# A change to a kernel

A Trainium2 kernel in Tile. Each change is traced through the code before it is run; then its result is given, and at the end why.

## The inputs

From the reference program:

~~~python
D_MODEL = 2048
BATCH = 1
SEQ = 256
DEPTH = 1
A_HEADS = 16
A_HEAD_DIM = 64
A_KV_GROUPS = 4
A_REP = A_HEADS // A_KV_GROUPS
A_WIDTH = A_HEADS * A_HEAD_DIM
A_KV_WIDTH = A_KV_GROUPS * A_HEAD_DIM
CMP_BLOCK = 32
CMP_STRIDE = 16
CMP_HIDDEN = 4 * A_HEAD_DIM
SEL_BLOCK = 64
SEL_TOPK = 16
SEL_QCHUNK = 32
WIN_SIZE = 512
FORCE_BONUS = 1.0e4
B_HEADS = 8
B_HEAD_DIM = 128
B_WIDTH = B_HEADS * B_HEAD_DIM
DILATION_PATTERNS = ((128, 1), (512, 4), (2048, 16))
BAND_BLOCK = 128
ROPE_THETA = 500000.0
ROPE_FRACTION = 4
EPS = 1e-6
NEG = -1e30
IN_SIZES = (A_WIDTH,) + (A_KV_WIDTH,) * 6 + (A_HEADS * 3, A_WIDTH) + (B_WIDTH,) * 4 + (D_MODEL, D_MODEL)
N_IN = sum(IN_SIZES)
IN_SPLITS = [int(s) for s in np.cumsum(IN_SIZES)[:-1]]
F32 = jnp.float32
CHUNK = 64
Q_BLOCK = 128
SSM_WIDTH = 1024
SSM_GROUP = 16
SSM_GROUPS = SSM_WIDTH // SSM_GROUP
SSM_STATE = 64
ATTN_WIDTH = 1024
N_HEADS = 8
HEAD_DIM = ATTN_WIDTH // N_HEADS // 2
V_DIM = 2 * HEAD_DIM
N_BUCKETS = 32
def setup_inputs(seed=0):
    out = dict(first_inputs(seed))
    for name, value in second_inputs(seed + 1).items():
        if name != "x":
            out[name + "_2"] = value
    return out
def setup_inputs(seed=0):
    import zlib
    import numpy as np
    out = dict(_drawn_inputs(seed))
    spreads = {}
    factors = {'b_ada': 3.169,
     'g_pre': 3.841,
     'g_post': 4.865,
     'pe_ck': 8.0,
     'pe_cv': 27.7,
     'norm1_w_2': 14.364,
     'lam_re_2': 64.0,
     'lam_im_2': 43.176,
     'log_step_2': 45.416,
     'ssm_b_re_2': 58.216,
     'ssm_b_im_2': 59.792,
     'ssm_c_re_2': 59.568,
     'ssm_c_im_2': 59.992,
     'b_glu_2': 35.889,
     'q_norm_w_2': 8.0,
     'k_norm_w_2': 8.0,
     'lambda_q1_2': 61.837,
     'lambda_k1_2': 26.921,
     'subln_w_2': 21.984,
     'norm2_w_2': 4.529,
     'lambda_q2_2': 8.0,
     'lambda_k2_2': 8.0}
    for name, (base, spread) in spreads.items():
        noise = np.random.default_rng([zlib.crc32(name.encode()), seed]).standard_normal(out[name].shape)
        drawn = base * np.exp(spread * noise) if base else spread * noise
        out[name] = __import__('jax').numpy.asarray(drawn.astype(out[name].dtype))
    for name, factor in factors.items():
        out[name] = (out[name] * factor).astype(out[name].dtype)
    return out
~~~

## The kernel

This version passes the check below. Parts that the changes do not touch are left out, as marked.

~~~python
import math
from contextlib import ExitStack
import numpy as np
import concourse.bass as bass
import concourse.tile as tile
from concourse import mybir
from concourse._compat import with_exitstack
F = mybir.dt.float32
R = mybir.dt.float32r
BF = mybir.dt.bfloat16
I32 = mybir.dt.int32
AF = mybir.ActivationFunctionType
ALU = mybir.AluOpType
AX = mybir.AxisListType
P = 128
S = 256
D = 2048
NEG = -1e30
TWO_PI = 2.0 * math.pi
MAGIC = 12582912.0
GELU_C = math.sqrt(2.0 / math.pi)
SUB, ADD, MUL, MAX = ALU.subtract, ALU.add, ALU.mult, ALU.max
def _pi_parts():
    parts, rest = [], np.longdouble("6.283185307179586476925286766559005768")
    for bits in (8, 9, 10):
        e = math.floor(math.log2(float(rest)))
        q = np.longdouble(2.0) ** (e - bits + 1)
        c = np.floor(rest / q) * q
        parts.append(float(c))
        rest = rest - c
    parts.append(float(np.float32(rest)))
    return parts
PI_PARTS = _pi_parts()
class K:
    def __init__(self, ctx, tc, a, out, dbg=None):
        self.tc, self.nc, self.a, self.out, self.dbg = tc, tc.nc, a, out, dbg
        self.lanes = [], []
        ec = ctx.enter_context
        self.cst = ec(tc.tile_pool(name="cst", bufs=1))
        self.wp = ec(tc.tile_pool(name="wp", bufs=1))
        self.io = ec(tc.tile_pool(name="io", bufs=1))
        self.sm = ec(tc.tile_pool(name="sm", bufs=4))
        self.ps = ec(tc.tile_pool(name="ps", bufs=1, space=bass.MemoryType.PSUM))
        self.dr = ec(tc.tile_pool(name="dr", bufs=1, space=bass.MemoryType.DRAM))
    def step(self):
        for lane in self.lanes:
            if lane:
                lane[0][2] += lane[0][1]
            while lane and lane[0][2] > 0:
                try:
                    lane[0][2] -= next(lane[0][0])
                except StopIteration:
                    lane.pop(0)
    def drain(self, lane=None):
        for q in self.lanes if lane is None else self.lanes[lane:lane + 1]:
            while q:
                for _ in q.pop(0)[0]:
                    pass
    def later(self, gen, rate, lane=0):
        self.lanes[lane].append([gen, rate, 0.0])
    def d(self, name, ap):
        if self.dbg is not None and name in self.dbg:
            self.nc.sync.dma_start(self.dbg[name], ap)
    def acc(self):
        return self.ps.tile([P, 512], F, tag="acc", name="acc", bufs=4)
    def pS(self):
        return self.ps.tile([P, 512], F, tag="pS", name="pS", bufs=2)
    def pT(self):
        return self.ps.tile([P, 512], F, tag="pT", name="pT", bufs=2)
    def ev(self, shape=(P, 512), dtype=F):
        return self.io.tile(list(shape), dtype, tag="ev", name="ev", bufs=3)
    def bv(self, shape=(P, 512), dtype=F):
        return self.io.tile(list(shape), dtype, tag="bv", name="bv", bufs=3)
    def small(self, n, name="small", shape=None):
        return self.sm.tile(shape or [P, n], F, tag=f"sm{n}", name=name, bufs=6)
    def split(self, n=2):
        wh = self.wp.tile([P, 2, 512], R, tag="wh", name="wh", bufs=3)
        wl = self.wp.tile([P, 2, 512], R, tag="wl", name="wl", bufs=3)
        return wh, wl
    def w32(self):
        return self.wp.tile([P, 4, 512], F, tag="w32", name="w32", bufs=3)
    def mm3(self, acc, xh, xl, wh, wl, start, stop):
        mm = self.nc.tensor.matmul
        mm(acc, xh, wh, start=start, stop=False)
        mm(acc, xh, wl, start=False, stop=False)
        mm(acc, xl, wh, start=False, stop=stop)
    def wunit(self, w, g, u):
        nc = self.nc
        w32 = self.w32()
        nc.sync.dma_start(w32, w[g, u])
        for h in range(2):
            wh, wl = self.split()
            src = w32[:, 2 * h:2 * h + 2, :]
            nc.scalar.copy(wh, src)
            nc.vector.tensor_tensor(wl, src, wh.bitcast(F), op=SUB)
            for kk in range(2):
                yield 4 * u + 2 * h + kk, wh[:, kk, :], wl[:, kk, :]
            self.step()
    def gemm(self, x, w, g, evac, units=None, k0=0, bank=None):
        xh, xl = x
        units = units if units is not None else range(w.shape[1])
        bank = bank or self.acc
        accs = [bank(), bank()]
        last = 4 * units[-1] + 3
        first = 4 * units[0]
        for u in units:
            for k, wh, wl in self.wunit(w, g, u):
                for t in range(2):
                    c = slice(t * P, t * P + P)
                    self.mm3(accs[t], xh[:, k - k0, c], xl[:, k - k0, c], wh, wl, k == first, k == last)
        for t in range(2):
            evac(t, accs[t])
# ... lines 113 to 115 left out
        accs = [self.acc(), self.acc()]
# ... lines 117 to 128 left out
    def transpose(self, dst, src, rows=P):
        self.nc.tensor.transpose(dst, src, self.ident[:rows, :rows])
    def t4(self, src):
        p = self.pT()
        for i in range(4):
            self.transpose(p[:, i * P:i * P + P], src[:, i * P:i * P + P])
        return p
    def hilo(self, h, l, src, scale=1.0):
        nc = self.nc
        if scale == 1.0:
            nc.scalar.copy(h, src)
            nc.vector.tensor_tensor(l, src, h.bitcast(F), op=SUB)
        else:
            nc.scalar.activation(h, src, AF.Copy, scale=scale)
            nc.vector.scalar_tensor_tensor(l, src, scale, h.bitcast(F), op0=MUL, op1=SUB)
    def rsqrt(self, out, ss, n, eps):
        w = ss.shape[-1]
        m = self.small(w, "ms", list(ss.shape))
        self.nc.vector.tensor_scalar(m, ss, 1.0 / n, eps, op0=MUL, op1=ADD)
        self.nc.gpsimd.tensor_tensor(out, m, self.mhalf[:, :w], op=ALU.pow)
    def sincos(self, sin, cos, ang, shape):
        nc, sm = self.nc, self.sm
        k = sm.tile(shape, F, tag="sck", name="sck", bufs=1)
        r = sm.tile(shape, F, tag="scr", name="scr", bufs=1)
# ... lines 153 to 164 left out
    def rope(self, x, cc, ss, half):
        nc = self.nc
        sh = list(x.shape)
        n = sh[1]
        t = self.sm.tile([P, n, 2 * half], F, tag="ropet", name="ropet", bufs=2)
        u = self.sm.tile([P, n, 2 * half], F, tag="ropeu", name="ropeu", bufs=2)
        b = [P, n, 2 * half]
        h = [P, n, half]
        nc.vector.tensor_tensor(t, x[:, :, :2 * half], cc.to_broadcast(b), op=MUL)
        nc.vector.tensor_tensor(u[:, :, :half], x[:, :, half:2 * half], ss[:, :, :half].to_broadcast(h), op=MUL)
        nc.vector.tensor_tensor(u[:, :, half:], x[:, :, :half], ss[:, :, half:].to_broadcast(h), op=MUL)
        nc.vector.tensor_tensor(x[:, :, :2 * half], t, u, op=ADD)
    def rope_tables(self, ang, n, half, name):
        nc = self.nc
        sn = self.sm.tile([P, n, half], F, tag=name + "sn", name="sn", bufs=1)
        cc = self.cst.tile([P, n, 2 * half], F, name=name + "cc")
        ss = self.cst.tile([P, n, 2 * half], F, name=name + "ss")
        self.sincos(sn, cc[:, :, :half], ang, [P, n, half])
        nc.vector.tensor_copy(cc[:, :, half:], cc[:, :, :half])
        nc.vector.tensor_scalar(ss[:, :, :half], sn, -1.0, None, op0=MUL)
        nc.vector.tensor_copy(ss[:, :, half:], sn)
        return cc, ss
    def consts(self):
# ... lines 188 to 192 left out
        self.ident = c.tile([P, P], F, name="ident")
        ld(self.ident, a["c_ident"])
        self.ccol = c.tile([P, 16], F, name="ccol")
        ld(self.ccol, a["c_cols"])
        self.vec = c.tile([P, 6, 16], F, name="vec")
        ld(self.vec, a["vecs"])
        self.ones = c.tile([P, P], F, name="ones")
        nc.vector.memset(self.ones, 1.0)
        self.mhalf = c.tile([P, 16], F, name="mhalf")
        nc.vector.memset(self.mhalf, -0.5)
    def tables(self, m):
        nc, a, c = self.nc, self.a, self.cst
        ld = nc.scalar.dma_start
        posi = c.tile([P, 3], I32, name="posi")
        ld(posi, a["pos"])
        inv = c.tile([P, 24], F, name="inv")
        ld(inv, a["c_inv"])
        cm = c.tile([P, 2, 2, 32], F, name="cmask")
        ld(cm, a["c_cmp"])
        self.cmask = cm
        rm = c.tile([P, 10], F, name="rmask")
        ld(rm, a["c_rows"])
        self.rmask = rm
        self.pe = c.tile([P, 2, 16], F, name="pe")
        ld(self.pe, a["pe"])
        self.identb = c.tile([P, P], BF, name="identb")
# ... lines 219 to 221 left out
        self.cnt = m.tile([P, S], F, name="cnt")
        nc.scalar.dma_start(self.cnt, a["c_cnt"])
        self.maska = m.tile([P, 2, P], BF, name="maska")
        nc.vector.tensor_copy(self.maska[:, 0, :], mb[:, :P])
        nc.vector.tensor_copy(self.maska[:, 1, :], mb[:, :P])
        self.maskb = m.tile([P, S], BF, name="maskb")
        nc.vector.tensor_copy(self.maskb, mb[:, P:384])
        posf = c.tile([P, 3], F, name="posf")
        nc.vector.tensor_copy(posf, posi)
        anga = c.tile([P, 3, 8], F, name="anga")
        angb = c.tile([P, 2, 16], F, name="angb")
# ... lines 233 to 236 left out
        self.ra = self.rope_tables(anga, 3, 8, "ra")
        self.rb = self.rope_tables(angb, 2, 16, "rb")
    def first(self):
        with ExitStack() as ctx:
            self._first(ctx)
    def _first(self, ctx):
        tc, nc, a = self.tc, self.nc, self.a
        m = ctx.enter_context(tc.tile_pool(name="b1", bufs=1))
        H = self.io.tile([P, 16, S], R, tag="H", name="hH")
        L = self.io.tile([P, 16, S], R, tag="L", name="hL")
        x = (H, L)
        crow = m.tile([1, D], F, tag="S9", name="crow")
        nc.sync.dma_start(crow, a["c_row"])
        ab = m.tile([P, 2, 4, 512], F, tag="S23", name="ab")
        ab = [ab[:, 0], ab[:, 1], m.tile([P, 4, 512], F, tag="S6", name="ab2")]
        nc.sync.dma_start(ab[0], a["w_ada_ss"][0, 0])
        xT = m.tile([P, 16, S], F, tag="S8", name="xT")
        for i in range(4):
            nc.sync.dma_start(xT[:, 4 * i:4 * i + 4, :], a["xT"][:, 4 * i:4 * i + 4, :])
        cb = m.tile([P, 4, 512], F, tag="S0", name="cb")
        for q in range(4):
            pc = self.pT()
            nc.tensor.matmul(pc, self.ones[:1, :], crow[:, q * 512:q * 512 + 512], start=True, stop=True)
            nc.scalar.copy(cb[:, q, :], pc)
        sq = m.tile([P, 2, 4, S], F, tag="S1", name="sq")
        for i in range(4):
            nc.scalar.activation(sq[:, min(i, 1)], xT[:, 4 * i:4 * i + 4, :], AF.Square)
            if i:
                nc.vector.tensor_tensor(sq[:, 0], sq[:, 0], sq[:, 1], op=ADD)
        sq = sq[:, 0]
        for w in (2, 1):
            nc.vector.tensor_tensor(sq[:, :w, :], sq[:, :w, :], sq[:, w:2 * w, :], op=ADD)
        pr = self.pT()
        for t in range(2):
            nc.tensor.matmul(pr[:, t:t + 1], sq[:, 0, t * P:t * P + P], self.ones[:, :1], start=True, stop=True)
        r = self.small(2, "r0")
        self.rsqrt(r, pr[:, :2], D, 1e-6)
        prb = self.pT()
        for t in range(2):
            dg = self.ev([P, P])
            nc.vector.tensor_scalar(dg, self.ident, r[:, t:t + 1], None, op0=MUL)
            nc.tensor.matmul(prb[:, t * P:t * P + P], self.ones, dg, start=True, stop=True)
        rb = m.tile([P, S], F, name="rbc")
        nc.scalar.copy(rb, prb[:, :S])
        b1 = self.cst.tile([P, 16], F, name="b1")
        nc.vector.tensor_scalar(b1, self.vec[:, 1, :], 1.0, None, op0=ADD)
        accs = [self.acc() for _ in range(4)] + [self.pS() for _ in range(2)]
        gs = m.tile([P, 16, 2], F, name="gs")
        parts = {}
        for tag, pool, gg in (("S1", m, (0, 1)), ("X", self.io, (2, 3)), ("S9", m, (4, 5))):
            pt = pool.tile([P, 2, 2, 512], F, tag=tag, name="part" + tag)
            for i, g in enumerate(gg):
                parts[g] = pt[:, i]
        def piece(g, units, add):
            pend = [self.pT(), self.pT()]
            lo, hi = 4 * units[0], 4 * units[-1] + 3
            for u in units:
                for k, wh, wl in self.wunit(a["w_in"], g, u):
                    for t in range(2):
                        c = slice(t * P, t * P + P)
                        self.mm3(pend[t], H[:, k, c], L[:, k, c], wh, wl, k == lo, k == hi)
            for t in range(2):
                if add:
                    nc.vector.tensor_tensor(parts[g][:, t, :], pend[t], parts[g][:, t, :], op=ADD)
                else:
                    nc.scalar.copy(parts[g][:, t, :], pend[t])
        pieces = {3: [(0, [0], 0)], 4: [(1, [0], 0)], 5: [(2, [0], 0)], 7: [(0, [1], 1), (1, [1], 1)],
                  8: [(2, [1], 1), (3, [0, 1], 0)], 9: [(4, [0, 1], 0)], 10: [(5, [0, 1], 0)],
                  11: [(0, [2], 1), (1, [2], 1)], 12: [(2, [2], 1), (3, [2], 1)], 13: [(4, [2], 1), (5, [2], 1)]}
        for j in range(16):
            for s in range(2):
                w = ab[(2 * j + s) % 3]
                if j or s:
                    nc.sync.dma_start(w, a["w_ada_ss"][j, s])
                pa = self.small(2, "pa")
                for q in range(2):
                    e = m.tile([P, 2, 512], F, tag="junk", name="junk")
                    nc.vector.scalar_tensor_tensor(e, w[:, 2 * q:2 * q + 2, :], 1.0, cb[:, 2 * q:2 * q + 2, :],
                                                   op0=MUL, op1=MUL, accum_out=pa[:, q:q + 1])
                if s == 0:
                    nc.vector.scalar_tensor_tensor(gs[:, j, 1:2], pa[:, 0:1], pa[:, 1:2], self.vec[:, 0, j:j + 1],
                                                   op0=ADD, op1=ADD)
                else:
                    nc.vector.scalar_tensor_tensor(gs[:, j, 0:1], pa[:, 0:1], pa[:, 1:2], b1[:, j:j + 1],
                                                   op0=ADD, op1=ADD)
                    nc.vector.tensor_tensor(gs[:, j, 0:1], gs[:, j, 0:1], self.vec[:, 2, j:j + 1], op=MUL)
            w = self.w32()
            nc.sync.dma_start(w[:, :3, :], a["w_in0"][j])
            halves = []
            for lo, n in ((0, 2), (2, 1)):
                wh, wl = self.split()
                nc.scalar.copy(wh[:, :n, :], w[:, lo:lo + n, :])
                nc.vector.tensor_tensor(wl[:, :n, :], w[:, lo:lo + n, :], wh[:, :n, :].bitcast(F), op=SUB)
                halves += [(wh[:, i, :], wl[:, i, :]) for i in range(n)]
            if j % 4 == 0:
                nc.vector.tensor_tensor(xT[:, j:j + 4, :], xT[:, j:j + 4, :],
                                        rb.unsqueeze(1).to_broadcast([P, 4, S]), op=MUL)
            xr = self.ev([P, S])
            nc.scalar.activation(xr, xT[:, j, :], AF.Identity, scale=gs[:, j, 0:1], bias=gs[:, j, 1:2])
            self.hilo(H[:, j, :], L[:, j, :], xr)
            for g in range(3):
                for t in range(2):
                    c = slice(t * P, t * P + P)
                    self.mm3(accs[2 * g + t], H[:, j, c], L[:, j, c], *halves[g], j == 0, j == 15)
            for p in pieces.get(j, ()):
                piece(*p)
        def second_half(g, evac):
            def ev(t, acc):
                nc.vector.tensor_tensor(parts[g][:, t, :], acc, parts[g][:, t, :], op=ADD)
                evac(t, parts[g][:, t, :])
            self.gemm(x, a["w_in"], g, ev, units=[3])
        self.tables(m)
        kc2 = m.tile([P, 2, 4, S], F, tag="S0", name="kc2")
        qk = m.tile([P, 2, 8, S], F, tag="S23", name="qk")
        qaT = qk[:, 0]
        kT = qk[:, 1].rearrange("p (g b) s -> p g b s", b=2)
        vA = m.tile([P, 2, 2, S], F, name="vA")
# ... lines 354 to 372 left out
        win = a["w_in"]
        def roped_T(dst, g, nh, tab, half):
            def evac(t, acc):
                e = self.ev()
                nc.scalar.copy(e, acc)
                self.rope(e.rearrange("p (h d) -> p h d", h=nh), tab[0][:, t:t + 1, :], tab[1][:, t:t + 1, :], half)
                p4 = self.t4(e)
                nc.vector.tensor_copy(dst[:, 4 * g:4 * g + 4, t * P:t * P + P], p4.rearrange("p (g q) -> p g q", g=4))
            return evac
        def ga_gates():
            wga = self.w32()
            nc.sync.dma_start(wga.rearrange("p a b -> p (a b)")[:, :768], a["w_ga"])
            wh, wl = self.split()
            src = wga.rearrange("p a b -> p (a b)")[:, :768]
            whv = wh.rearrange("p a b -> p (a b)")[:, :768]
            wlv = wl.rearrange("p a b -> p (a b)")[:, :768]
            nc.scalar.copy(whv, src)
            nc.vector.tensor_tensor(wlv, src, whv.bitcast(F), op=SUB)
            pg = self.pT()
            for k in range(16):
                c = slice(48 * k, 48 * k + 48)
                o = pg[:48, :S]
                nc.tensor.matmul(o, whv[:, c], H[:, k, :], start=k == 0, stop=False)
                nc.tensor.matmul(o, wlv[:, c], H[:, k, :], start=False, stop=False)
                nc.tensor.matmul(o, whv[:, c], L[:, k, :], start=False, stop=k == 15)
            gaT = m.tile([48, S], F, name="gaT")
            nc.scalar.copy(gaT, pg[:48, :S])
            pg2 = self.pT()
            for t in range(2):
                self.transpose(pg2[:, t * 64:t * 64 + 48], gaT[:, t * P:t * P + P], 48)
            gate = m.tile([P, 2, 48], F, name="gate")
            nc.scalar.activation(gate, pg2[:, :128].rearrange("p (t n) -> p t n", t=2)[:, :, :48], AF.Tanh, scale=0.5)
            nc.vector.tensor_scalar(gate, gate, 0.5, 0.5, op0=MUL, op1=ADD)
            return gate
        gacc = None
        def gate_row(gacc):
            for k in range(16):
# ... lines 410 to 412 left out
                for q in range(4):
                    c = slice(q * 512, q * 512 + 512)
                    if k == 0:
                        nc.vector.tensor_scalar(gacc[:, c], wv[:, c], self.ccol[:, k:k + 1], None, op0=MUL)
                    else:
                        nc.vector.scalar_tensor_tensor(gacc[:, c], wv[:, c], self.ccol[:, k:k + 1], gacc[:, c],
                                                       op0=MUL, op1=ADD)
                    yield 0.6
            for n in range(4):
                c = slice(n * 512, n * 512 + 512)
                pg = self.pT()
                nc.tensor.matmul(pg, self.ones, gacc[:, c], start=True, stop=True)
                bg = self.bv()
                nc.sync.dma_start(bg, a["b_gate"][:, c].to_broadcast([P, 512]))
                gp = self.bv()
                nc.sync.dma_start(gp, a["g_post"][:, c].to_broadcast([P, 512]))
                nc.vector.tensor_tensor(bg, pg, bg, op=ADD)
                nc.vector.tensor_tensor(gacc[:, c], bg, gp, op=MUL)
                yield 1.2
        for g in range(2):
            second_half(g, roped_T(qaT, g, 8, self.ra, 8))
        gate = ga_gates()
        box = {}
        self.later(self.compress(m, kc2, box), 1.0)
        def silu_T(dst, g):
            def evac(t, acc):
                th = self.ev()
                nc.scalar.activation(th, acc, AF.Tanh, scale=0.5)
                nc.vector.scalar_tensor_tensor(th, th, 1.0, acc, op0=ADD, op1=MUL)
                p4 = self.t4(th)
                nc.scalar.activation(dst[:, 4 * g:4 * g + 4, t * P:t * P + P],
                                     p4.rearrange("p (g q) -> p g q", g=4), AF.Copy, scale=0.5)
            return evac
        zaT = m.tile([P, 8, S], F, tag="S6", name="zaT")
        for g in range(2):
            second_half(2 + g, silu_T(zaT, g))
        self.drain()
        oa = self.io.tile([P, 2, 8, S], R, tag="X", name="oa")
        self.later(self.attn_a(m, oa, qaT, kT, vA, box["kcT"], box["vV"], gate, zaT), 0.9)
        qbT = m.tile([P, 8, S], F, tag="S1", name="qbT")
        for g in range(2):
            second_half(4 + g, roped_T(qbT, g, 4, self.rb, 16))
        kbT = m.tile([P, 8, S], F, tag="S0", name="kbT")
        vB = m.tile([P, 2, 1024], F, tag="S9", name="vB")
        for g in range(2):
            self.gemm(x, win, 6 + g, roped_T(kbT, g, 4, self.rb, 16))
        for g in range(2):
            self.gemm(x, win, 8 + g, lambda t, acc, g=g: nc.scalar.copy(vB[:, t, g * 512:g * 512 + 512], acc))
        self.drain()
        zbT = m.tile([P, 8, S], F, tag="S6", name="zbT")
        for g in range(2):
            self.gemm(x, win, 10 + g, silu_T(zbT, g))
        ob = m.tile([P, 2, 8, S], R, tag="S23", name="ob")
        self.drain()
        self.later(self.attn_b(m, ob, qbT, kbT, vB, zbT), 1.2)
        tma = m.tile([P, 2, D], F, tag="S8", name="tma")
        for n in range(4):
            c = slice(n * 512, n * 512 + 512)
            self.gemm(x, win, 12 + n, lambda t, acc: nc.scalar.activation(tma[:, t, c], acc, AF.Tanh, scale=0.5))
        self.drain()
        self.d("oa", oa.bitcast(F)[:, 0])
        self.d("ob", ob.bitcast(F)[:, 0])
        gacc = m.tile([P, D], F, tag="S9", name="gacc")
        for n in range(4):
            c = slice(n * 512, n * 512 + 512)
            tb = {}
            def ev_mb(t, acc):
                tb[t] = m.tile([P, 512], F, tag="pts", name="tmb", bufs=2)
                nc.scalar.activation(tb[t], acc, AF.Tanh, scale=0.5)
            def ev_a(t, acc):
                nc.vector.scalar_tensor_tensor(tma[:, t, c], tma[:, t, c], 1.0, acc, op0=ADD, op1=MUL)
            def ev_b(t, acc):
                nc.vector.scalar_tensor_tensor(tb[t], tb[t], 1.0, acc, op0=ADD, op1=MUL)
                nc.vector.tensor_tensor(tma[:, t, c], tma[:, t, c], tb[t], op=ADD)
# ... lines 487 to 492 left out
        H2 = self.io.tile([P, 16, S], R, tag="H", name="mH")
        L2 = self.io.tile([P, 16, S], R, tag="L", name="mL")
# ... lines 495 to 500 left out
        x1 = self.x1 = self.io.tile([P, 2, D], F, tag="X", name="x1")
        nc.sync.dma_start(x1, a["x"])
        og = m.tile([P, 2, D], F, tag="S8", name="og")
        ss = self.cst.tile([P, 2, 4], F, name="ss0")
        for n in range(4):
            c = slice(n * 512, n * 512 + 512)
            def ev_o(t, acc):
                j = self.ev()
                nc.scalar.activation(j, acc, AF.Square, accum_out=ss[:, t, n:n + 1])
                nc.vector.tensor_tensor(og[:, t, c], acc, gacc[:, c], op=MUL)
# ... lines 511 to 515 left out
        H3 = self.io.tile([P, 16, S], R, tag="H", name="x1H")
        L3 = self.io.tile([P, 16, S], R, tag="L", name="x1L")
        ss1 = self.cst.tile([P, 2, 4], F, name="ss1")
# ... lines 519 to 526 left out
    def norm_T(self, H, L, n, t, src, v, ss):
        nc = self.nc
        p4 = self.t4(src)
        j = self.ev()
        nc.scalar.activation(j, src, AF.Square, accum_out=ss[:, t, n:n + 1])
        e = self.ev([P, 4, P])
        sc = self.vec[:, v, 4 * n:4 * n + 4].unsqueeze(2).to_broadcast([P, 4, P])
        nc.vector.tensor_tensor(e, p4.rearrange("p (g q) -> p g q", g=4), sc, op=MUL)
        cc = slice(t * P, t * P + P)
        self.hilo(H[:, 4 * n:4 * n + 4, cc], L[:, 4 * n:4 * n + 4, cc], e)
    def norm_r(self, ss):
        nc = self.nc
        r = self.cst.tile([P, 3, 2], F, name="rn")
        s1 = self.small(2, "s1")
        nc.vector.tensor_reduce(s1, ss, axis=AX.X, op=ADD)
        self.rsqrt(r[:, 0, :], s1, D, 1e-6)
        nc.vector.tensor_scalar(r[:, 1, :], r[:, 0, :], 0.5, None, op0=MUL)
        return r
    def gelu2(self, y, tmp, shape):
        nc = self.nc
        nc.vector.tensor_tensor(tmp, y, y, op=MUL)
        nc.vector.tensor_scalar(tmp, tmp, 0.044715, 1.0, op0=MUL, op1=ADD)
        nc.vector.tensor_tensor(tmp, tmp, y, op=MUL)
        nc.scalar.activation(tmp, tmp, AF.Tanh, scale=GELU_C)
        nc.vector.scalar_tensor_tensor(y, tmp, 1.0, y, op0=ADD, op1=MUL)
    def compress(self, m, kc2, box):
        nc, a = self.nc, self.a
        blk = m.tile([P, 2, 16, 4, 16], F, tag="S1", name="blk")
        nc.vector.memset(blk[:, :, :, :, 15:16], 0.0)
        for br in range(2):
            for g in range(4):
                for hf in range(2):
                    pp = slice(64 * hf, 64 * hf + 64)
                    src = kc2[pp, br, g, hf:hf + 1]
                    win = bass.AP(tensor=src.tensor, offset=src.offset, ap=[list(src.ap[0]), [2, 16], [16, 15]])
                    pe = self.pe[pp, br, :].unsqueeze(2).to_broadcast([64, 16, 15])
                    nc.vector.tensor_tensor(blk[pp, br, :, g, :15], win, pe, op=ADD)
                yield 0.7
        w2 = m.tile([P, 2, 2, 64], F, name="wc2")
        nc.scalar.dma_start(w2, a["w_c2"])
        kcT = m.tile([P, P], F, name="kcT")
        vV = m.tile([P, 8, P], F, tag="junk", name="vV")
        ph = self.pS()
        for u in range(2):
            ws = []
# ... lines 572 to 591 left out
        for br in range(2):
            pt = hT2[:, :, 64 * br:64 * br + 64]
            if br == 0:
                hT = m.tile([P, 2, 4, 2, 16], F, tag="hT", name="hTk")
# ... lines 596 to 602 left out
                kk = m.tile([P, 1, 64], F, name="kcr")
                nc.scalar.copy(kk[:, 0, :], pk[:, :64])
                self.rope(kk, self.ra[0][:, 2:3, :], self.ra[1][:, 2:3, :], 8)
                kb = m.tile([P, 2, 64], F, name="kcb")
# ... lines 607 to 612 left out
            else:
                hT = m.tile([P, 2, 2, 2, 4, 16], F, tag="hT", name="hTv")
# ... lines 615 to 630 left out
    def attn_a(self, m, oa, qaT, kT, vA, kcT, vV, gate, zaT):
        nc = self.nc
        pcT = m.tile([P, 2, 2, P], F, name="pcT")
        for t in range(2):
            sc = m.tile([P, 16, 16], F, tag="csc", name="csc", bufs=1)
# ... lines 636 to 661 left out
        for pr in range(8):
            g = pr // 2
            for t in range(2):
# ... lines 665 to 671 left out
                for h2 in range(2):
# ... lines 673 to 679 left out
                    p = m.tile([P, 2, nk], F, tag="p", name="p", bufs=2)
# ... lines 681 to 693 left out
                    pts = m.tile([P, n, P], F, tag="pts", name="pts", bufs=2)
# ... lines 695 to 710 left out
    def attn_b(self, m, ob, qbT, kbT, vB, zbT):
        nc = self.nc
        sc = 128.0 ** -0.5
        for h in range(8):
            pts = m.tile([P, 3, P], F, tag="pts", name="pts", bufs=2)
            for t in range(2):
# ... lines 717 to 725 left out
                p = m.tile([P, nk], F, tag="p", name="p", bufs=2)
# ... lines 727 to 746 left out
    def second(self):
        with ExitStack() as ctx:
            self._second(ctx)
    def ssm_pre(self, m, co):
        nc, a = self.nc, self.a
        q = m.tile([P, 3, 32], F, tag="TW", name="ssmq", bufs=2)
        nc.scalar.dma_start(q, a["ssm_q"])
        bb = m.tile([P, 2, 32, 16], F, name="ssmb")
        nc.scalar.dma_start(bb.rearrange("p r i c -> p r (i c)"), a["ssm_b"])
        cm = m.tile([P, 2, 32, 16], F, name="ssmc")
        nc.scalar.dma_start(cm.rearrange("p r i c -> p r (i c)"), a["ssm_c"])
        dg = m.tile([P, 24], F, name="ssmd")
        nc.scalar.dma_start(dg, a["ssm_dk"])
        zs = [m.tile([P, 2, 4, 2, 16], F, name=f"z{i}") for i in range(1)]
        kd = [m.tile([P, 2, P], F, name=f"kd{i}") for i in range(1)]
# ... lines 762 to 765 left out
        TT = nc.vector.tensor_tensor
        nc.vector.tensor_scalar(lr, lr, -1e-4, None, op0=ALU.min)
        nc.scalar.activation(ls, ls, AF.Exp)
        w = m.tile([P, 10, 32], F, tag="TW", name="ssmw", bufs=2)
# ... lines 770 to 775 left out
        A = m.tile([P, 2, 32, 8], F, name="apow")
# ... lines 777 to 805 left out
        A8 = m.tile([P, 3, 32], F, name="apow8")
# ... lines 807 to 820 left out
    def ssm(self, m, ud, co, yT, yhl):
        nc = self.nc
        A, A8, bb, cm, dg, zs, kd = co
        TT = nc.vector.tensor_tensor
# ... lines 825 to 828 left out
        U2 = m.tile([P, 8, 16, 16], F, tag="Y2", name="U2")
# ... lines 830 to 832 left out
        uE = m.tile([P, 2, 2048], F, tag="S23", name="uE")
        u3 = uE[:, 0, :].rearrange("p (b q c) -> p b q c", b=16, q=4)
        E = uE[:, 1, :].rearrange("p (c r i) -> p c r i", r=2, i=32)
# ... lines 836 to 844 left out
        for e in range(8):
            W = m.tile([P, 1152], F, tag="VW", name="W", bufs=2)[:, :1024].rearrange(
# ... lines 847 to 858 left out
            WT = m.tile([P, 2, 4, P], F, tag="TW", name="WT", bufs=2)
# ... lines 860 to 876 left out
        for c in range(2, 32):
            t0 = m.tile(b2, F, tag="sc0", name="sc0", bufs=2)
            t1 = m.tile(b2, F, tag="sc1", name="sc1", bufs=2)
# ... lines 880 to 884 left out
        Y2 = m.tile([P, 8, 16, 16], F, tag="Y2", name="Y2")
        def taps(e, then):
            V = m.tile([P, 1152], F, tag="VW", name="V", bufs=2).rearrange("p (r q l c) -> p r q l c", r=2, q=4, l=9)
# ... lines 888 to 912 left out
            kw = self.dr.tile([P, S], F, name=f"kw{e}")
# ... lines 914 to 916 left out
        def toeplitz(kw):
            T = m.tile([P, 8, P], F, tag="TW", name="T", bufs=2)
            k0 = kw[0:1, 0:1]
            for l in range(8):
                nc.sync.dma_start(T[16 * l:16 * l + 16],
                                  bass.AP(tensor=k0.tensor, offset=k0.offset + 16 * (l + 1),
                                          ap=[[S, 16], [16 * S, 8], [1, P]]))
            return T
# ... lines 925 to 939 left out
        held = None
        for e in range(8):
            T = []
# ... lines 943 to 947 left out
        for b in range(2):
            y = m.tile([P, 1152], F, tag="VW", name="yT", bufs=2)[:, :1024].rearrange("p (q n) -> p q n", q=4)
# ... lines 950 to 957 left out
        y2 = m.tile([P, 2, 8, S], R, tag="S23", name="yhl")
# ... lines 959 to 964 left out
    def _second(self, ctx):
        tc, nc, a = self.tc, self.nc, self.a
        m = ctx.enter_context(tc.tile_pool(name="b2", bufs=1))
        x, win, r1 = self.x, a["w_in_2"], self.r1
        x1 = self.x1
        self.xd = self.dr.tile([P, 2, D], F, name="xd")
        hb = m.tile([P, 8], F, name="hb")
        nc.scalar.dma_start(hb, a["ssm_bg"])
        nc.vector.tensor_scalar(hb, hb, 0.5, None, op0=MUL)
        ud = self.dr.tile([S, 1024], F, name="ud")
        def ev_u(g):
            def evac(t, acc):
                e = self.ev()
                nc.scalar.activation(e, acc, AF.Copy, scale=r1[:, 0, t:t + 1])
                nc.gpsimd.dma_start(ud[t * P:t * P + P, 512 * g:512 * g + 512], e)
            return evac
# ... lines 981 to 989 left out
        ls = m.tile([P, 2], F, name="lams")
        nc.vector.tensor_reduce(ls, lp, axis=AX.X, op=ADD)
        nc.scalar.activation(ls, ls, AF.Exp)
        nlam = m.tile([P, 1], F, name="nlam")
        nc.vector.tensor_tensor(nlam, ls[:, 1:2], ls[:, 0:1], op=SUB)
        nc.vector.tensor_scalar(nlam, nlam, -(0.8 - 0.6), None, op0=ADD)
        qkw = m.tile([P, 3], F, name="qkw")
        nc.scalar.dma_start(qkw, a["qk_w"])
        wq = m.tile([P, 2], F, name="wq")
        nc.vector.tensor_scalar(wq[:, 0:1], qkw[:, 0:1], qkw[:, 1:2], 64.0 ** -0.5, op0=MUL, op1=MUL)
        nc.vector.tensor_scalar(wq[:, 1:2], qkw[:, 2:3], 1.0 - (0.8 - 0.6), None, op0=MUL)
        rel = m.tile([32, 8], F, name="rel")
        nc.scalar.dma_start(rel, a["rel"])
        hot = m.tile([32, 512], F, tag="S8", name="hot")
        nc.scalar.dma_start(hot, a["c_hot"])
        anti = m.tile([P, P], F, name="anti")
# ... lines 1006 to 1010 left out
        bd = self.dr.tile([8, 512], F, name="bd")
        nc.scalar.dma_start(bd, bv)
        nc.gpsimd.dma_start(self.xd, x1)
        qk = self.io.tile([P, 2, 8, S], F, tag="X", name="qk2")
        qT, kT = qk[:, 0], qk[:, 1]
        v2 = m.tile([P, 2, 1024], F, name="v2")
        def ev_qk(dst, g, w):
            def evac(t, acc):
                e = self.ev([P, 8, 64])
                ef = e.rearrange("p h d -> p (h d)")
                nc.scalar.activation(ef, acc, AF.Copy, scale=r1[:, 0, t:t + 1])
                sq = self.ev([P, 8, 64])
                nc.scalar.activation(sq.rearrange("p h d -> p (h d)"), acc, AF.Square, scale=r1[:, 0, t:t + 1])
                ss = self.small(8, "qks")
                nc.vector.tensor_reduce(ss, sq, axis=AX.X, op=ADD)
                rq = self.small(8, "qkr")
                self.rsqrt(rq, ss, 64, 1e-6)
                nc.vector.tensor_tensor(e, e, rq.unsqueeze(2).to_broadcast([P, 8, 64]), op=MUL)
                p4 = self.t4(ef)
                d = dst[:, 4 * g:4 * g + 4, t * P:t * P + P]
                pv = p4.rearrange("p (g q) -> p g q", g=4)
                if w is None:
                    nc.vector.tensor_copy(d, pv)
                else:
                    nc.scalar.activation(d, pv, AF.Copy, scale=w)
            return evac
        ya = m.tile([P, 2, 8, S], R, tag="S8", name="ya")
# ... lines 1038 to 1045 left out
        tg = self.dr.tile([8, 2, P, 512], F, name="tg")
        for n in range(8):
            def ev_gate(t, acc):
                e = self.ev()
                nc.scalar.activation(e, acc, AF.Tanh, scale=r1[:, 1, t:t + 1])
                nc.gpsimd.dma_start(tg[n, t], e)
            self.gemm(x, win, 8 + n, ev_gate)
        self.drain(0)
        def gates(n):
            gt = [self.ev(), self.ev()]
            for t in range(2):
                nc.sync.dma_start(gt[t], tg[n, t])
            return gt
        m1 = self.io.tile([P, 2, D], F, tag="X", name="m1")
# ... lines 1060 to 1062 left out
            def ev_pa(t, acc):
                nc.vector.scalar_tensor_tensor(m1[:, t, c], gt[t], 1.0, acc, op0=ADD, op1=MUL)
# ... lines 1065 to 1067 left out
        y2 = m.tile([P, 2, 8, S], R, tag="S8", name="y2")
        for g in range(2):
            def ev_glu(n, acc):
                k = 4 * g + n
                e = self.ev([P, S])
                nc.scalar.activation(e, acc, AF.Tanh, scale=0.5, bias=hb[:, k:k + 1])
                nc.vector.scalar_tensor_tensor(e, e, 1.0, yT[k % 2][:, k // 2, :], op0=ADD, op1=MUL)
                self.hilo(y2[:, 0, k, :], y2[:, 1, k, :], e, 0.25)
            self.gemm_b(yhl, a["w_glu_2"], g, ev_glu)
        self.d("y2", y2.bitcast(F)[:, 0])
        H = self.io.tile([P, 16, S], R, tag="H", name="m2H")
        L = self.io.tile([P, 16, S], R, tag="L", name="m2L")
# ... lines 1080 to 1082 left out
            def ev_ps(t, acc):
                nc.vector.scalar_tensor_tensor(gt[t], gt[t], 1.0, acc, op0=ADD, op1=MUL)
                nc.vector.tensor_tensor(gt[t], gt[t], m1[:, t, c], op=ADD)
                p4 = self.t4(gt[t])
                cc = slice(t * P, t * P + P)
                self.hilo(H[:, 4 * n:4 * n + 4, cc], L[:, 4 * n:4 * n + 4, cc],
                          p4.rearrange("p (g q) -> p g q", g=4), 0.5)
            self.gemm((y2[:, 0], y2[:, 1]), a["w_proj_ssm_2"], n, ev_ps)
        H2 = self.io.tile([P, 16, S], R, tag="H", name="x2H")
        L2 = self.io.tile([P, 16, S], R, tag="L", name="x2L")
        ss = self.cst.tile([P, 2, 4], F, name="ss2")
        x1 = self.x1 = self.io.tile([P, 2, D], F, tag="X", name="x2")
# ... lines 1095 to 1097 left out
            def ev_o(t, acc):
                nc.vector.tensor_tensor(x1[:, t, c], acc, x1[:, t, c], op=ADD)
# ... lines 1100 to 1106 left out
    def attn_d(self, m, h4, ya, qT, kT, v2, nlam, wq, bd, anti):
        nc = self.nc
        if True:
            eo = [m.tile([P, 512], F, tag="eo", name="eo", bufs=2) for _ in range(2)]
            for hh in range(4):
# ... lines 1112 to 1117 left out
                bias = m.tile([P, P + S], F, tag="bias", name="bias")
# ... lines 1119 to 1121 left out
                p = m.tile([P, 2, P + S], F, tag="p", name="p", bufs=2)
# ... lines 1123 to 1150 left out
                pts = m.tile([P, 3, P], F, tag="pts", name="pts", bufs=1)
# ... lines 1152 to 1181 left out
        nc.scalar.activation(d, o, AF.Square, scale=2.0 ** -70)
# ... lines 1183 to 1198 left out
        nc.vector.tensor_tensor(o, o, r1.unsqueeze(2).to_broadcast(b), op=MUL)
    def ffn(self):
        with ExitStack() as ctx:
            tc, nc, a = self.tc, self.nc, self.a
            m = ctx.enter_context(tc.tile_pool(name="ff", bufs=1))
            x, r2, x2 = self.x, self.r2, self.x1
            base = 0
            for part, nf in enumerate((6, 5)):
                aT = m.tile([P, 2, 4 * nf, S], R, tag="aT", name="aT")
                for f in range(nf):
                    sg = {}
                    def ev_g(t, acc):
                        sg[t] = m.tile([P, 512], F, tag="sg", name="sg", bufs=4)
                        nc.scalar.activation(sg[t], acc, AF.Silu, scale=r2[:, 0, t:t + 1])
                    def ev_u(t, acc):
                        nc.vector.scalar_tensor_tensor(sg[t], acc, r2[:, 0, t:t + 1], sg[t], op0=MUL, op1=MUL)
                        p4 = self.t4(sg[t])
                        cc = slice(t * P, t * P + P)
                        self.hilo(aT[:, 0, 4 * f:4 * f + 4, cc], aT[:, 1, 4 * f:4 * f + 4, cc],
                                  p4.rearrange("p (g q) -> p g q", g=4))
# ... lines 1219 to 1222 left out
                    def ev_d(t, acc):
                        nc.vector.tensor_tensor(x2[:, t, c], acc, x2[:, t, c], op=ADD)
                        if part == 1:
                            nc.sync.dma_start(self.out[t, :, c], x2[:, t, c])
# ... lines 1227 to 1230 left out
def kernel_body(ctx: ExitStack, tc: tile.TileContext, a, out, dbg=None):
    k = K(ctx, tc, a, out, dbg)
    k.consts()
    k.first()
    k.second()
    k.ffn()
def _blocked(w):
    kk, n = w.shape
    return np.ascontiguousarray(w.reshape(kk // 512, 4, P, n // 512, 512).transpose(3, 0, 2, 1, 4))
def _cols(v):
    return v.reshape(-1, P).T
# ... lines 1242 to 1249 left out
    def cnt(dist):
        return np.where(dist >= 0, (dist <= 128).astype(f) + (dist % 4 == 0) + (dist % 16 == 0), 0.0).astype(f)
# ... lines 1252 to 1267 left out
def _lay(i):
    sq = {k: np.asarray(v)[0] if np.asarray(v).ndim > 1 and k not in ("c", "positions", "rel_bias_2") else np.asarray(v)
          for k, v in i.items()}
# ... lines 1271 to 1288 left out
    parts = np.split(sq["w_in"], np.cumsum(sizes)[:-1], axis=1)
# ... lines 1290 to 1300 left out
    def gp(v):
        return v.reshape((32, 2) + v.shape[1:]).reshape((32, P) + v.shape[2:])
# ... lines 1303 to 1310 left out
    o["ssm_dk"] = np.concatenate([dk, np.tile(np.eye(16, dtype=np.float32), (8, 1))], axis=1)
    o["qk_w"] = np.stack([np.tile(sq["q_norm_w_2"], 2), np.tile(sq["k_norm_w_2"], 2), sq["subln_w_2"]], axis=1)
# ... lines 1313 to 1319 left out
def kernel(**inputs):
# ... lines 1321 to 1325 left out
    for name, v in lay.items():
        arrays[f"in_{name}_dram"] = v
        args[name] = nc.dram_tensor(f"in_{name}_dram", v.shape, mybir.dt.from_np(v.dtype), kind="ExternalInput").ap()
    out = nc.dram_tensor("out_0_dram", (2, P, D), F, kind="ExternalOutput").ap()
# ... lines 1330 to 1334 left out
~~~

## The check

Each version is built for the chip and then run in the instruction-level simulator with its race detector on. The run must end, and the outputs must be finite and agree with the reference within bounds. A version can fail by a data race, a semaphore race, a deadlock, NaN or inf, wrong values, a read of memory that it has not written, or a refusal by the build. The simulator fills memory that was never written with NaN and refuses most reads of bytes that still belong to an earlier tile. Tile gives a tile its slot at its first write; tiles of one tag take their slots in the order in which the code first writes them, while other ready work may be reordered; a deadlock over slots is found when the kernel is built. The race detector takes semaphore waits and drains, with what follows from them, as order. Queue order serves between TensorE's matmuls and transposes, except in the row-tile case below; on another engine it does not order a compute instruction's write after an earlier compute instruction's read, whatever the distance. It also counts as data races, when nothing orders them, two engines on one PSUM bank and 32-partition quadrant, reads included; two matmuls from different row tiles of one tiling mode into one bank and quadrant; and two Pool instructions in which different Q7 cores both read or both write the same 16 partitions, the cores being counted from each operand's start partition. A wait on an engine's compute instruction covers its earlier compute instructions. Most reads of SBUF or PSUM bytes last written under another tensor's name are refused, padding included.

## Change 1, to the kernel above

~~~diff
--- before.py
+++ after.py
@@ -249,64 +249,23 @@
         nc.sync.dma_start(crow, a["c_row"])
         ab = m.tile([P, 2, 4, 512], F, tag="S23", name="ab")
         ab = [ab[:, 0], ab[:, 1], m.tile([P, 4, 512], F, tag="S6", name="ab2")]
-        nc.sync.dma_start(ab[0], a["w_ada_ss"][0, 0])
+        for s in range(2):
+            nc.sync.dma_start(ab[s], a["w_ada_ss"][0, s])
         xT = m.tile([P, 16, S], F, tag="S8", name="xT")
         for i in range(4):
             nc.sync.dma_start(xT[:, 4 * i:4 * i + 4, :], a["xT"][:, 4 * i:4 * i + 4, :])
         cb = m.tile([P, 4, 512], F, tag="S0", name="cb")
         for q in range(4):
-            pc = self.pT()
+            pc = self.pT() if q % 2 == 0 else self.pS()
             nc.tensor.matmul(pc, self.ones[:1, :], crow[:, q * 512:q * 512 + 512], start=True, stop=True)
             nc.scalar.copy(cb[:, q, :], pc)
-        sq = m.tile([P, 2, 4, S], F, tag="S1", name="sq")
-        for i in range(4):
-            nc.scalar.activation(sq[:, min(i, 1)], xT[:, 4 * i:4 * i + 4, :], AF.Square)
-            if i:
-                nc.vector.tensor_tensor(sq[:, 0], sq[:, 0], sq[:, 1], op=ADD)
-        sq = sq[:, 0]
-        for w in (2, 1):
-            nc.vector.tensor_tensor(sq[:, :w, :], sq[:, :w, :], sq[:, w:2 * w, :], op=ADD)
-        pr = self.pT()
-        for t in range(2):
-            nc.tensor.matmul(pr[:, t:t + 1], sq[:, 0, t * P:t * P + P], self.ones[:, :1], start=True, stop=True)
-        r = self.small(2, "r0")
-        self.rsqrt(r, pr[:, :2], D, 1e-6)
-        prb = self.pT()
-        for t in range(2):
-            dg = self.ev([P, P])
-            nc.vector.tensor_scalar(dg, self.ident, r[:, t:t + 1], None, op0=MUL)
-            nc.tensor.matmul(prb[:, t * P:t * P + P], self.ones, dg, start=True, stop=True)
-        rb = m.tile([P, S], F, name="rbc")
-        nc.scalar.copy(rb, prb[:, :S])
         b1 = self.cst.tile([P, 16], F, name="b1")
         nc.vector.tensor_scalar(b1, self.vec[:, 1, :], 1.0, None, op0=ADD)
-        accs = [self.acc() for _ in range(4)] + [self.pS() for _ in range(2)]
         gs = m.tile([P, 16, 2], F, name="gs")
-        parts = {}
-        for tag, pool, gg in (("S1", m, (0, 1)), ("X", self.io, (2, 3)), ("S9", m, (4, 5))):
-            pt = pool.tile([P, 2, 2, 512], F, tag=tag, name="part" + tag)
-            for i, g in enumerate(gg):
-                parts[g] = pt[:, i]
-        def piece(g, units, add):
-            pend = [self.pT(), self.pT()]
-            lo, hi = 4 * units[0], 4 * units[-1] + 3
-            for u in units:
-                for k, wh, wl in self.wunit(a["w_in"], g, u):
-                    for t in range(2):
-                        c = slice(t * P, t * P + P)
-                        self.mm3(pend[t], H[:, k, c], L[:, k, c], wh, wl, k == lo, k == hi)
-            for t in range(2):
-                if add:
-                    nc.vector.tensor_tensor(parts[g][:, t, :], pend[t], parts[g][:, t, :], op=ADD)
-                else:
-                    nc.scalar.copy(parts[g][:, t, :], pend[t])
-        pieces = {3: [(0, [0], 0)], 4: [(1, [0], 0)], 5: [(2, [0], 0)], 7: [(0, [1], 1), (1, [1], 1)],
-                  8: [(2, [1], 1), (3, [0, 1], 0)], 9: [(4, [0, 1], 0)], 10: [(5, [0, 1], 0)],
-                  11: [(0, [2], 1), (1, [2], 1)], 12: [(2, [2], 1), (3, [2], 1)], 13: [(4, [2], 1), (5, [2], 1)]}
-        for j in range(16):
+        def modulation(j):
             for s in range(2):
                 w = ab[(2 * j + s) % 3]
-                if j or s:
+                if j:
                     nc.sync.dma_start(w, a["w_ada_ss"][j, s])
                 pa = self.small(2, "pa")
                 for q in range(2):
@@ -320,6 +279,55 @@
                     nc.vector.scalar_tensor_tensor(gs[:, j, 0:1], pa[:, 0:1], pa[:, 1:2], b1[:, j:j + 1],
                                                    op0=ADD, op1=ADD)
                     nc.vector.tensor_tensor(gs[:, j, 0:1], gs[:, j, 0:1], self.vec[:, 2, j:j + 1], op=MUL)
+        modulation(0)
+        sq = m.tile([P, 2, 4, S], F, tag="S1", name="sq")
+        pr = [self.pT(), self.pT()]
+        for i in range(4):
+            nc.scalar.activation(sq[:, i % 2], xT[:, 4 * i:4 * i + 4, :], AF.Square)
+            for k in range(4):
+                for t in range(2):
+                    nc.tensor.matmul(pr[t][:, :1], sq[:, i % 2, k, t * P:t * P + P], self.ones[:, :1],
+                                     start=i + k == 0, stop=i + k == 6)
+        r = self.small(2, "r0")
+        for t in range(2):
+            self.rsqrt(r[:, t:t + 1], pr[t][:, :1], D, 1e-6)
+        prb = self.pT()
+        for t in range(2):
+            dg = self.ev([P, P])
+            nc.vector.tensor_scalar(dg, self.ident, r[:, t:t + 1], None, op0=MUL)
+            nc.tensor.matmul(prb[:, t * P:t * P + P], self.ones, dg, start=True, stop=True)
+        rb = m.tile([P, S], F, name="rbc")
+        nc.scalar.copy(rb, prb[:, :S])
+        accs = [self.acc() for _ in range(4)] + [self.pS() for _ in range(2)]
+        parts = {}
+        for tag, pool, gg in (("X", self.io, (0, 1, 2, 3)), ("S9", m, (4, 5)), ("S1", m, (6, 7))):
+            pt = pool.tile([P, len(gg), 2, 512], F, tag=tag, name="part" + tag)
+            for i, g in enumerate(gg):
+                parts[g] = pt[:, i]
+        def piece(g, lo, hi):
+            pend = [self.pT(), self.pT()]
+            for k0 in range(lo, hi, 4):
+                n = min(4, hi - k0)
+                w32 = self.w32()
+                nc.sync.dma_start(w32[:, :n, :], a["w_in"][g, k0 // 4][:, k0 % 4:k0 % 4 + n, :])
+                for h in range(0, n, 2):
+                    wh, wl = self.split()
+                    nc.scalar.copy(wh, w32[:, h:h + 2, :])
+                    nc.vector.tensor_tensor(wl, w32[:, h:h + 2, :], wh.bitcast(F), op=SUB)
+                    for i in range(2):
+                        k = k0 + h + i
+                        for t in range(2):
+                            c = slice(t * P, t * P + P)
+                            self.mm3(pend[t], H[:, k, c], L[:, k, c], wh[:, i], wl[:, i], k == lo, k == hi - 1)
+            for t in range(2):
+                if lo:
+                    nc.vector.tensor_tensor(parts[g][:, t, :], pend[t], parts[g][:, t, :], op=ADD)
+                else:
+                    nc.scalar.copy(parts[g][:, t, :], pend[t])
+        pieces = {3: [(0, 0, 4), (1, 0, 4)], 4: [(2, 0, 4), (3, 0, 4)], 5: [(4, 0, 4), (5, 0, 4)], 6: [(6, 0, 4), (7, 0, 4)], 7: [(0, 4, 8), (1, 4, 8)], 8: [(2, 4, 8), (3, 4, 8)], 9: [(4, 4, 8), (5, 4, 8)], 10: [(6, 4, 8), (7, 4, 8)], 11: [(0, 8, 12), (1, 8, 12)], 12: [(2, 8, 12), (3, 8, 12)], 13: [(4, 8, 12), (5, 8, 12)], 14: [(6, 8, 12), (7, 8, 12)]}
+        for j in range(16):
+            if j:
+                modulation(j)
             w = self.w32()
             nc.sync.dma_start(w[:, :3, :], a["w_in0"][j])
             halves = []
@@ -328,12 +336,10 @@
                 nc.scalar.copy(wh[:, :n, :], w[:, lo:lo + n, :])
                 nc.vector.tensor_tensor(wl[:, :n, :], w[:, lo:lo + n, :], wh[:, :n, :].bitcast(F), op=SUB)
                 halves += [(wh[:, i, :], wl[:, i, :]) for i in range(n)]
-            if j % 4 == 0:
-                nc.vector.tensor_tensor(xT[:, j:j + 4, :], xT[:, j:j + 4, :],
-                                        rb.unsqueeze(1).to_broadcast([P, 4, S]), op=MUL)
             xr = self.ev([P, S])
-            nc.scalar.activation(xr, xT[:, j, :], AF.Identity, scale=gs[:, j, 0:1], bias=gs[:, j, 1:2])
-            self.hilo(H[:, j, :], L[:, j, :], xr)
+            nc.vector.scalar_tensor_tensor(xr, xT[:, j, :], gs[:, j, 0:1], rb, op0=MUL, op1=MUL)
+            nc.scalar.activation(H[:, j, :], xr, AF.Identity, bias=gs[:, j, 1:2])
+            nc.vector.scalar_tensor_tensor(L[:, j, :], xr, gs[:, j, 1:2], H[:, j, :].bitcast(F), op0=ADD, op1=SUB)
             for g in range(3):
                 for t in range(2):
                     c = slice(t * P, t * P + P)
@@ -433,7 +439,9 @@
             second_half(g, roped_T(qaT, g, 8, self.ra, 8))
         gate = ga_gates()
         box = {}
-        self.later(self.compress(m, kc2, box), 1.0)
+        z8 = m.tile([P, 2, 8 * S], F, tag="S8", name="z8")
+        zaT = z8[:, 0].rearrange("p (k s) -> p k s", k=8)
+        self.later(self.compress(m, kc2, z8[:, 1], box), 1.0)
         def silu_T(dst, g):
             def evac(t, acc):
                 th = self.ev()
@@ -443,22 +451,20 @@
                 nc.scalar.activation(dst[:, 4 * g:4 * g + 4, t * P:t * P + P],
                                      p4.rearrange("p (g q) -> p g q", g=4), AF.Copy, scale=0.5)
             return evac
-        zaT = m.tile([P, 8, S], F, tag="S6", name="zaT")
         for g in range(2):
             second_half(2 + g, silu_T(zaT, g))
         self.drain()
         oa = self.io.tile([P, 2, 8, S], R, tag="X", name="oa")
         self.later(self.attn_a(m, oa, qaT, kT, vA, box["kcT"], box["vV"], gate, zaT), 0.9)
+        kbT = m.tile([P, 8, S], F, tag="S0", name="kbT")
+        for g in range(2):
+            second_half(6 + g, roped_T(kbT, g, 4, self.rb, 16))
         qbT = m.tile([P, 8, S], F, tag="S1", name="qbT")
         for g in range(2):
             second_half(4 + g, roped_T(qbT, g, 4, self.rb, 16))
-        kbT = m.tile([P, 8, S], F, tag="S0", name="kbT")
         vB = m.tile([P, 2, 1024], F, tag="S9", name="vB")
         for g in range(2):
-            self.gemm(x, win, 6 + g, roped_T(kbT, g, 4, self.rb, 16))
-        for g in range(2):
             self.gemm(x, win, 8 + g, lambda t, acc, g=g: nc.scalar.copy(vB[:, t, g * 512:g * 512 + 512], acc))
-        self.drain()
         zbT = m.tile([P, 8, S], F, tag="S6", name="zbT")
         for g in range(2):
             self.gemm(x, win, 10 + g, silu_T(zbT, g))
@@ -549,9 +555,9 @@
         nc.vector.tensor_tensor(tmp, tmp, y, op=MUL)
         nc.scalar.activation(tmp, tmp, AF.Tanh, scale=GELU_C)
         nc.vector.scalar_tensor_tensor(y, tmp, 1.0, y, op0=ADD, op1=MUL)
-    def compress(self, m, kc2, box):
+    def compress(self, m, kc2, blk, box):
         nc, a = self.nc, self.a
-        blk = m.tile([P, 2, 16, 4, 16], F, tag="S1", name="blk")
+        blk = blk.rearrange("p (b k g c) -> p b k g c", b=2, k=16, g=4)
         nc.vector.memset(blk[:, :, :, :, 15:16], 0.0)
         for br in range(2):
             for g in range(4):
~~~

### Trace

1. Hunks in order.
   - Prologue: `ab[0]` and `ab[1]` (S23) are both preloaded. `pc` alternates pT and pS. The old sum of squares, `accs`, `parts` and `piece` are removed and re-placed, and `modulation(j)` becomes a function with `if j:`.
   - `modulation(0)` runs first. `sq` (S1) is reduced by matmul into two pT banks, and `rsqrt` runs per column. `parts` become X (0-3), S9 (4,5), S1 (6,7). New `piece(g, lo, hi)` and a new schedule.
   - The in-place scaling of `xT` is gone. xr, H and L are formed by other instructions.
   - `z8` (S8) holds zaT and the compress block. zaT leaves S6.
   - kbT comes before qbT, with `second_half(6 + g)`. One `self.drain()` is removed.
   - `compress` takes `blk` as an argument.

2. Does each `modulation` find its weights? j=0 uses `ab[0]` and `ab[1]`, both loaded with `w_ada_ss[0, s]`. j=1 uses indices 2 and 3%3=0, each loaded under `if j`. j=15 uses 30%3=0 and 31%3=1, loaded too. The call for j=0 needs cb, gs, b1 and vec: cb is filled by four copies before it, b1 and gs are created before it, and vec is loaded in `consts`. Loop trips call `modulation(j)` only for j>0, so column 0 is written once.

3. PSUM in the prologue. cb takes pT, pS, pT, pS, each freed by its scalar copy. `pr` then takes both pT slots. `prb` is a third pT tile: is there a cycle? Its slot is `pr[0]`'s, whose last reader is the `tensor_scalar` in `rsqrt` for t=0, which depends on nothing in prb. No cycle. `accs` take four acc and two pS, and the pS tiles from cb are already copied out. That is 8 banks in all.

4. Accumulation flags. `start=i + k == 0` holds only at i=0,k=0; `stop=i + k == 6` only at i=3,k=3, since both stop at 3. The t=0 and t=1 groups interleave, and the Trainium skill's PSUM page says one group's first-matmul clear covers the whole bank in its quadrants. Here they are two tiles padded to separate banks, so neither clear touches the other. The middle trip i=2 rewrites `sq[:, 0]` after the i=0 matmuls read it: a write after read inside one tile, which Tile guards with a semaphore. All 16 blocks of 128 rows contribute, so the sum equals the old one.

5. `rsqrt(r[:, t:t + 1], pr[t][:, :1], ...)`: w=1, m is [P,1] under tag sm1, and mhalf[:, :1] matches. VectorE reads PSUM; GpSimd reads only m and mhalf in SBUF, so it never touches PSUM. If sm1 is new it costs six tiny slots; growth is small and the total cannot be formed.

6. New `parts` sizes. X: 4·2·512·4 = 16384 B, equal to oa (2·8·256·4). S9: 8192 B, equal to crow. S1: 8192 B, equal to sq. No tag grows. First-write order in S1 is sq, partS1 (j=6), qbT; in S9 crow, partS9 (j=5), vB; in X part, then oa.

7. Do the pieces cover k 0..11 for groups 0..7? Groups 0,1 come at j=3,7,11; groups 2,3 at 4,8,12; 4,5 at 5,9,13; 6,7 at 6,10,14, with ranges 0-4, 4-8, 8-12. The piece (0,0,4) at j=3 reads H rows 0..3, and row 3 is written above it in the same trip. (6,8,12) at j=14 reads rows 8..11. `second_half` adds unit 3, rows 12..15. Full coverage, each once. `if lo` is false for the first range, so the partial is copied before any add reads it.

8. Inside `piece`, k0=0: n=4, h=0 and 2, k=0,1,2,3. start at k=lo, stop at k=hi-1=3. The source `a["w_in"][g, 0][:, 0:4, :]` is [P,4,512], the same layout as `wunit` uses. wh and wl are fully written [P,2,512]. Two pend tiles use the two pT slots and are freed by copy or add before the next piece.

9. xr = xT·gs0·rb, [P,256] on each tensor operand. H = round(xr + gs1). L = (xr + gs1) − H through `bitcast(F)`. Before, xr already held gs0·(xT·rb)+gs1. The products differ only in rounding order, and L takes what H lost. The inputs start at partition 0, so the two-quadrant hazard is absent. rb is written by `nc.scalar.copy(rb, prb[:, :S])` before j=0.

10. `z8`: 2·2048·4 = 16384 B, equal to xT. xT's last read is at j=15, before it. zaT is z8[:, 0] as 8×256; blk is z8[:, 1] with 2·16·4·16 = 2048 elements. The memset writes c=15 and the adds write c=0..14 on both partition halves, so every element is written before the reads. The reading lines in compress are left out; shape and axes equal the old blk.

11. Lifetime of z8 after removal of the drain. attn_a reads zaT, and may now still be running through the zbT gemms. zbT takes S6, whose earlier tile on the printed lines is ab2, finished at j=15. The next S8 writer is tma, after the later `self.drain()` that precedes attn_b. ob (S23), which replaces qaT/kT, is likewise first written by attn_b after that drain. So no slot cycle arises.

12. kbT in S0 follows kc2, whose readers in compress were drained before oa. qbT in S1 follows partS1: `second_half(6 + g)` for both g is emitted before qbT's first write. `second_half(4 + g)` is emitted before vB's first write to S9. oa in X follows parts 0..3, all consumed before the `self.drain()` ahead of it. Had qbT come first, S1 would cycle; the swapped order closes that.

13. zbT's `silu_T` beside attn_a draws ev and pT, as `roped_T` does, and each is freed by a following reader. attn_a's inner lines are left out, so their bank use is unseen, but the generator runs whole segments between wunits, where a gemm holds two of four acc banks as in the kbT gemms.

14. Weighing: no fault was found. The riskiest new access is zaT inside z8, read by attn_a past the removed drain; the remaining `self.drain()` before `attn_b` and tma closes it. The forecast is that the version passes, with residual risk in unseen lines and the space total.

Verdict before the run: it passes the check (chance of passing: 89 in 100).

### Result

The version passed the check.

## Why change 1 passed

A near version deadlocked:

~~~text
DeadlockException: Deadlock detected!
Tile blk_2222 (needed by I-2223, InstMemset from kernel.py::561) is waiting for a slot of tag 'S1' of pool 'b1' (bufs=1); all of that tag's slots are held by partS1_193.
Tile w32_2359 (needed by I-2360, InstDMACopy from kernel.py::580) is waiting for a slot of tag 'w32' (without tag= or offset=, a tile's tag is its name) of pool 'wp' (bufs=3); all of that tag's slots are held by w32_2337, w32_2339, w32_2357.
If the tiles on a line above must be live at the same time, raise bufs= for their tag or give some of them another tag.
  line 1336, in kernel: with tile.TileContext(nc, schedule_with_timeline_sim=True) as tc:
~~~

From that version to this one:

~~~diff
--- before.py
+++ after.py
@@ -440,5 +440,7 @@
         gate = ga_gates()
         box = {}
-        self.later(self.compress(m, kc2, box), 1.0)
+        z8 = m.tile([P, 2, 8 * S], F, tag="S8", name="z8")
+        zaT = z8[:, 0].rearrange("p (k s) -> p k s", k=8)
+        self.later(self.compress(m, kc2, z8[:, 1], box), 1.0)
         def silu_T(dst, g):
             def evac(t, acc):
@@ -450,5 +452,4 @@
                                      p4.rearrange("p (g q) -> p g q", g=4), AF.Copy, scale=0.5)
             return evac
-        zaT = m.tile([P, 8, S], F, tag="S6", name="zaT")
         for g in range(2):
             second_half(2 + g, silu_T(zaT, g))
@@ -465,5 +466,4 @@
         for g in range(2):
             self.gemm(x, win, 8 + g, lambda t, acc, g=g: nc.scalar.copy(vB[:, t, g * 512:g * 512 + 512], acc))
-        self.drain()
         zbT = m.tile([P, 8, S], F, tag="S6", name="zbT")
         for g in range(2):
@@ -556,7 +556,7 @@
         nc.scalar.activation(tmp, tmp, AF.Tanh, scale=GELU_C)
         nc.vector.scalar_tensor_tensor(y, tmp, 1.0, y, op0=ADD, op1=MUL)
-    def compress(self, m, kc2, box):
+    def compress(self, m, kc2, blk, box):
         nc, a = self.nc, self.a
-        blk = m.tile([P, 2, 16, 4, 16], F, tag="S1", name="blk")
+        blk = blk.rearrange("p (b k g c) -> p b k g c", b=2, k=16, g=4)
         nc.vector.memset(blk[:, :, :, :, 15:16], 0.0)
         for br in range(2):
~~~

The easiest place to break was tag S1 of pool `b1`, which has one slot. Change 1 puts the partial sums of groups 6 and 7 there. Their last readers are in `second_half(6 + g, ...)`, written after the `self.drain()` that finishes `compress`.

The near version still made `blk` with `tag="S1"` inside `compress`. Its message names that pair: `blk_2222`, needed by the memset I-2223, waits for S1, held by `partS1_193`. The readers that would free `partS1` come later in the code, behind work of `compress`. The `w32` line shows weight loads stuck too, with all three slots held. That they pile up behind the blocked `compress` is likely.

This version receives `blk` as `z8[:, 1]`, from `z8 = m.tile([P, 2, 8 * S], F, tag="S8", name="z8")`. The earlier S8 tile is `xT`, last read at j=15, so the memset needs no later reader. The size stays 16384 bytes. In S1 only `qbT` then follows `partS1`, and `second_half(6 + g, ...)` stands before it. The rule, one slot per tile, taken at its first write, comes from the message and the stated check.

On a chip. No chip run of this version is shown, and a pass in the simulator leaves that open.

The trace in hindsight. The forecast was right. Steps 6, 10 and 12 decide it: the S1 order sq, partS1, qbT, and `z8` after `xT`. No step names the cycle the near version met, `blk` behind `partS1`; step 14 ranks `zaT` as riskiest instead.

Step 11 is false in "finished at j=15": `ab2` is index 2 of `(2 * j + s) % 3`, last met at 2·14+1=29, so j=14; 30 and 31 give 0 and 1. Step 13 is false in "between wunits": `self.step()` stands inside `wunit`, once per half, so twice per unit.

Step 12's claim that `qbT` first would cycle is not run. Steps 10 and 13 rested partly on left-out lines of `compress` and `attn_a`; the pass settles those doubts for the simulator only.

To carry over. When a change keeps a tile alive longer in a tag with one slot, list every later tile of that tag, those made inside helpers included, and check that the old tile's last reader is written before the new tile's first write.
